# A change to a kernel

A Trainium2 kernel in raw Bass. Each change is traced through the code before it is run; then its result is given, and at the end why.

## The inputs

From the reference program:

~~~python
D_MODEL = 2048
BATCH = 1
SEQ = 256
DEPTH = 2
CHUNK = 64
EPS = 1e-6
D_POOL = D_MODEL // 2
POOL_WINDOWS = (2, 4, 8, 16)
N_POOL_GROUPS = len(POOL_WINDOWS)
POOL_GROUP = D_POOL // N_POOL_GROUPS
D_CONV = D_MODEL // 2
CONV_K = 31
D_AB_IN = D_POOL + 2 * D_CONV
D_SHORT = D_MODEL
SHORT_K = 3
D_FF = 4 * D_MODEL
N_EVEN = (DEPTH + 1) // 2
N_ODD = DEPTH // 2
DEPTH_2 = 1
N_ATT_HEADS = 8
HEAD_DIM = 128
ATT_WIDTH = N_ATT_HEADS * HEAD_DIM
MOBA_BLOCK = 256
MOBA_TOPK = 3
Q_CHUNK = 128
N_SGU_GROUPS = 8
SGU_GROUP_DIM = 128
SGU_WIDTH = N_SGU_GROUPS * SGU_GROUP_DIM
SGU_CHUNK = 128
IN_SPLITS = (ATT_WIDTH, ATT_WIDTH, ATT_WIDTH, ATT_WIDTH,
             SGU_WIDTH, SGU_WIDTH, SGU_WIDTH,
             D_MODEL, D_MODEL)
IN_WIDTH = 4 * ATT_WIDTH + 3 * SGU_WIDTH + 2 * D_MODEL
NEG_INF = -1e30
_drawn_inputs = setup_inputs
def setup_inputs(seed=0):
    out = dict(first_inputs(seed))
    for name, value in second_inputs(seed + 1).items():
        if name != "x":
            out[name + "_2"] = value
    return out
def setup_inputs(seed=0):
    import zlib
    import numpy as np
    out = dict(_drawn_inputs(seed))
    spreads = {}
    factors = {'ffn_pre_g': 2.84,
     'ffn_post_g': 3.299,
     'conv_ln_g': 4.443,
     'conv_ln_b': 5.141,
     'norm_g_2': 8.0,
     'q_norm_g_2': 30.011,
     'k_norm_g_2': 30.722,
     'sgu_norm_g_2': 27.69,
     'b_spatial_2': 5.959}
    for name, (base, spread) in spreads.items():
        noise = np.random.default_rng([zlib.crc32(name.encode()), seed]).standard_normal(out[name].shape)
        drawn = base * np.exp(spread * noise) if base else spread * noise
        out[name] = __import__('jax').numpy.asarray(drawn.astype(out[name].dtype))
    for name, factor in factors.items():
        out[name] = (out[name] * factor).astype(out[name].dtype)
    return out
~~~

## The kernel

This version passes the check below. Parts that the changes do not touch are left out, as marked.

~~~python
import numpy as np
import concourse.bass as bass
from concourse import mybir
from concourse.alu_op_type import AluOpType as ALU
from collections import namedtuple
from contextlib import ExitStack
F32 = mybir.dt.float32
F32R = mybir.dt.float32r
ACT = mybir.ActivationFunctionType
AXIS = mybir.AxisListType
P = 128
TOK = 256
# ... lines 13 to 15 left out
GK = CH // P
# ... lines 17 to 19 left out
CONV_K = 31
# ... lines 21 to 26 left out
HD = 128
HPC = CH // HD
# ... lines 29 to 38 left out
TAP_SLOTS = 2
# ... lines 40 to 43 left out
STEP_K = 2
# ... lines 45 to 48 left out
for _name, _n in (("mix_pre0", 16), ("mix_pre1", 16), ("ffn_pre0", 16), ("ffn_pre1", 16), ("pre2", 16),
                  ("pool_scale", 8), ("conv_b", 8), ("ln_g", 8), ("ln_b", 8), ("b_spatial", 8),
                  ("q_g", 1), ("k_g", 1)):
# ... lines 52 to 64 stand in the diff
C_L0, C_M0, C_L1, C_M1, C_L2 = 0, 14, 62, 78, 126
N_CHUNKS = 160
def up_chunk(layer, b, j):
# ... lines 68 to 70 left out
def chunk_table(t):
# ... lines 72 to 94 left out
    for j in range(NG):
        for k, part in enumerate((1, 2, 0)):
# ... lines 97 to 100 left out
    for r, (part, j) in enumerate(((0, 0), (0, 1), (1, 0), (1, 1), (2, 0), (2, 1), (3, 0), (3, 1), (5, 0), (5, 1),
# ... lines 102 to 134 left out
EARLY_TAPS = 21
DVE_TAPS = []
for _b in (0, 2, 4, 6):
    DVE_TAPS += [(_b, _k) for _k in range(CONV_K)] + [(_b, "join")]
DVE_TAPS += [(7, _k) for _k in range(EARLY_TAPS, CONV_K)] + [(7, "join0"), (7, "join1")]
ACT_TAPS = [(_b, _k) for _b in (1, 3, 5) for _k in range(CONV_K)] + [(7, _k) for _k in range(EARLY_TAPS)]
TAP_FROM, ACT_TAP_TO, DVE_TAP_TO = 11, 55, 58
def taps_at(taps, s, end):
    if not TAP_FROM <= s < end:
        return []
    n, steps = len(taps), end - TAP_FROM
    return taps[n * (s - TAP_FROM) // steps:n * (s + 1 - TAP_FROM) // steps]
def pool_adds(taps):
    last = {1: CONV_K - 1, 3: CONV_K - 1, 5: CONV_K - 1, 7: EARLY_TAPS - 1}
    for b, k in taps:
        if k >= 2 and (k % 2 == 1 or k == last[b]):
            yield b, k // 2
        if k == last[b]:
            yield b, "join"
def pre_fills(p):
    return [("pre", p, 0, tt, h) for tt in range(NT) for h in range(2)] + \
           [("pre", p, g, h) for g in range(1, NG) for h in range(2)]
def turn_order():
    two = range(2)
# ... lines 159 to 165 stand in the diff
    yield from [("ln", tt, h) for tt in two for h in two]
    yield from [("silu", j, h) for j in two for h in two]
    for layer in two:
        yield from pre_fills(1 + 2 * layer)
        yield from [("h", layer, b, j, h) for b in range(NB) for j in two for h in two]
        if layer == 0:
            yield from pre_fills(2)
            for j in range(NG):
                yield from [("cu", j, h) for h in two] + [("bg", j, h) for h in two]
    yield from pre_fills(4)
    yield from [("qk", r, h) for r in range(4) for h in two]
    yield from [("ws", h) for h in two]
    for r in range(8, 14):
        for i in range(8):
            if (r, i) in SGU_AT:
                yield from [("sgu", (r - 11) // 2, tt) for tt in two]
            if (r, i) == (12, 5):
                yield from [("zb", 0, h) for h in two]
            for task, h in att_tasks(PE_ATT_AT, r, i):
                if task == "scores":
                    yield ("sc", h)
                elif task == "values":
                    yield ("av", h)
    yield from [("ao", 0, h) for h in two] + [("zb", 1, h) for h in two] + [("ao", 1, h) for h in two]
    yield from [("merged", g, h) for g in range(NG) for h in two]
def small_banks():
# ... lines 192 to 194 left out
    for key in turn_order():
        if key[0] == "pre" and key[1] > 0 and key[2] in BY_VECTOR:
            continue
        if key[0] not in by_vector or key[1] not in by_vector[key[0]]:
            yield key
class Signal:
    def __init__(self, sem, keys):
        self.sem, self.at, self.said = sem, {k: n + 1 for n, k in enumerate(keys)}, 0
    def of(self, *key):
        return self.at[key]
# ... lines 205 to 208 left out
def build(nc, t):
    ctx = ExitStack()
    with ctx:
        def sbuf(name, cols, dt=F32):
            return ctx.enter_context(nc.sbuf_tensor(name, [P, cols], dt))[:, :]
        def semaphore(name):
            return ctx.enter_context(nc.semaphore(name))
        def signal(name, keys):
            return Signal(semaphore(name), list(keys))
        chunks = chunk_table(t)
        n_steps = [c.nk // STEP_K for c in chunks]
        STAGE = (0, C_M0, C_L1, C_M1, C_L2, N_CHUNKS)
# ... lines 221 to 223 left out
        for first, end in zip(STAGE[:-1], STAGE[1:]):
            rest = first
            if first > 0:
                for half in range(2):
                    SEQ += [(first + n, 2 * half + i) for n in range(3) for i in range(2)]
                for half in range(2, 4):
                    SEQ += [(c, 2 * half + i) for c in (first, first + 1) for i in range(2)]
                SEQ += [(first + 2, i) for i in range(4, 8)]
                rest = first + 3
            while rest < end:
                if rest in (6, 10) or rest in FIRST_DOWN:
                    for half in range(2):
                        SEQ += [(c, 2 * half + i) for c in (rest, rest + 1) for i in range(2)]
# ... lines 237 to 245 left out
        POS = {step: s for s, step in enumerate(SEQ)}
        S0 = [POS[c, 0] for c in range(N_CHUNKS)] + [STEPS]
        S_END = [POS[c, n_steps[c] - 1] + 1 for c in range(N_CHUNKS)]
# ... lines 249 to 265 left out
        par = sbuf("par", N_PAR)
        ident = sbuf("ident", P)
# ... lines 268 to 284 left out
        rows = z_flat[0]
# ... lines 286 to 327 left out
        def par_col(name, k):
            at = (ROWS[name] if name in ROWS else name) + k
            return par[:, at:at + 1]
# ... lines 331 to 342 left out
        par_loaded, first_loaded, pool_w_loaded = (semaphore(n) for n in ("par_loaded", "first_loaded", "pool_w_loaded"))
        gain_loaded, ws_loaded, sgu_loaded, out_written = (
            semaphore(n) for n in ("gain_loaded", "ws_loaded", "sgu_loaded", "out_written"))
        tiles = range(NT)
        two = range(2)
# ... lines 348 to 367 left out
        AUX_N = {k: n for n, k in enumerate(aux)}
        CAST = [k for k in turn_order() if k[0] in ("pre", "mix", "silu", "h", "bg", "ao", "zb", "merged")]
        tile0_done = signal("tile0_done", [(c,) for c in by_token])
# ... lines 371 to 377 stand in the diff
        POOL_ADDS = list(pool_adds(ACT_TAPS))
        tap_made = signal("tap_made", [add for add in POOL_ADDS if add[1] != "join"])
        gate_made = signal("gate_made", [(q, tt) for q in range(4) for tt in tiles])
# ... lines 381 to 424 left out
        top_made = signal("top_made", [(h,) for h in range(HEADS)])
        bias_made = signal("bias_made", [(h,) for h in range(HEADS)])
        inv_made = signal("inv_made", [(h,) for h in range(HEADS)])
# ... lines 428 to 434 stand in the diff
        x_half = signal("x_half", [(p,) for p in range(4)])
        hi_second = signal("hi_second", [(p,) for p in range(1, 5)])
        gained = signal("gained", [(p, n, tt) for p in range(4) for n in range(NG) for tt in tiles])
# ... lines 438 to 447 left out
            took = act_took if evicted_by(c) == "ACT" else dve_took
            return took.sem, took.of(c, tt)
        def aux_done(key):
# ... lines 451 to 458 stand in the diff
                return conv_fed.sem, conv_fed.of(*key)
            said = {"win": pooled_made, "ln": ln_made, "silu": aff_made, "bg": y_made, "sgu": sgu_made, "sc": masked}
            if kind in said:
                return said[kind].sem, said[kind].of(*key[1:])
            return o_made.sem, o_made.of(key[1], 1)
        Z_USES = [("rows",), ("v", 0), ("v", 1), ("v", 2), ("v", 3), ("u", 0), ("p", 0), ("u", 1), ("p", 1), ("n", 0), ("n", 1)]
# ... lines 465 to 472 left out
        for n in range(NG):
            Z_USES += [("ga", n), ("gb", n)]
        Z_N = {k: n for n, k in enumerate(Z_USES)}
# ... lines 476 to 482 stand in the diff
                return c_turned.sem, c_turned.of(*rest)
            if kind == "b":
                return b_turned.sem, b_turned.of(*rest)
            if kind == "ws":
                return ws_turned.sem, ws_turned.of()
            if kind == "qk":
# ... lines 489 to 492 left out
            if kind == "h":
                return turned.sem, turned.of(*rest)
            if kind in by_pe:
                return aux_filled.sem, aux_filled.of(by_pe[kind], *rest, 1)
            if kind == "n":
                return aux_filled.sem, aux_filled.of("silu", 1, 1)
            if kind == "vb_tmp":
                return total_made.sem, total_made.of("vb", *rest)
            if kind == "gelu":
                return gelu_made.sem, gelu_made.of(*rest)
            if kind == "zb_tmp":
                return zb_gated.sem, zb_gated.of(*rest, 1)
            if kind == "ga":
# ... lines 506 to 512 left out
        def aux_bank(*key):
            n = AUX_N[key]
            return bank[4 + (n % (AUX_BANKS - 1) if n < FIRST_FILLS else (n - FIRST_FILLS) % AUX_BANKS)]
# ... lines 516 to 527 left out
        def main_bank(c, tt):
            if c in THIRD:
                return aux_bank("pre", THIRD.index(c) + 1, 0, 0, tt)
# ... lines 531 to 550 left out
        def sync_program(e):
            def load_x(g):
                e.dma_start(x[:, :, g * CH:(g + 1) * CH], x_dram[:, :, g * CH:(g + 1) * CH]).then_inc(x_loaded[g], 16)
            def load_weights(n):
                c, k = load_row[n]
                row = chunks[c].row0 + k * GK * P
# ... lines 557 to 564 left out
                src = w[row:row + GK * P, :].rearrange("(k p) c -> p k c", p=P)
                at_col = 0
                for col, width in pieces:
                    e.dma_start(dst[:, :, at_col:at_col + width], src[:, :, col:col + width]).then_inc(raw_loaded[slot], 16)
                    at_col += width
            def load_rows(n, k):
                c, i = load_row[n]
                row = chunks[c].row0 + (i * GK + k) * P
                dst = w_raw[:, n, k * CH:(k + 1) * CH].rearrange("p (j c) -> p j c", j=2)
                src = chunks[c].w[row:row + P, :].rearrange("p (j c) -> p j c", c=D_POOL)
# ... lines 575 to 580 stand in the diff
                                  ("conv_ln_g", "ln_g"), ("conv_ln_b", "ln_b"), ("q_norm_g_2", "q_g"), ("k_norm_g_2", "k_g")):
                    n = t[name].shape[1] // P
                    e.dma_start(rows[ROWS[key]:ROWS[key] + n, 0:P],
                                t[name].rearrange("l (k p) -> (l k) p", p=P)).then_inc(par_loaded, 16)
# ... lines 585 to 592 stand in the diff
            def load_gain(p):
                src = (t["mix_post_g"][0], t["ffn_post_g"][0], t["mix_post_g"][1], t["ffn_post_g"][1])[p]
                if p == 0:
                    e.wait_ge(aux_filled.sem, aux_filled.of("win", 1, 1))
# ... lines 597 to 626 left out
            for n in range(RAW_SLOTS, LOADS):
# ... lines 628 to 633 left out
                for p, c in enumerate((7, C_M0 + 1, C_L1 + 3, C_M1 + 1)):
# ... lines 635 to 661 left out
        def split_steps(e, stage, one, at):
            first, end = S0[STAGE[stage]], S_END[STAGE[stage + 1] - 1]
            for s in range(first, end - HELD):
                upto = s + AHEAD
                if stage > 0 and s < first + OPEN:
                    upto = min(upto, first + SPLIT_SLOTS - 1)
# ... lines 668 to 670 left out
                yield SEQ[s]
# ... lines 672 to 674 left out
        def split_hi_rows(e, s, k):
            part = slice(k * CH, (k + 1) * CH)
            e.wait_ge(rows_loaded[STEP_K * s + k], 16)
            e.activation(w_hi[:, s, part], raw_step(s)[:, part], ACT.Copy).then_inc(half_hi if k == 0 else hi_made, 1)
        def split_hi(e, s):
# ... lines 680 to 688 left out
            e.activation(w_hi[:, s % SPLIT_SLOTS, :], raw_step(s), ACT.Copy).then_inc(hi_made, 1)
# ... lines 690 to 707 left out
        def step_matmuls(e, c, i, which, done):
# ... lines 709 to 711 left out
            for k in range(STEP_K):
# ... lines 713 to 716 left out
                for tt in which:
                    tok = slice(tt * P, (tt + 1) * P)
                    ps = main_bank(c, tt)
                    first, last = i == 0 and k == 0, i == n - 1 and k == STEP_K - 1
# ... lines 721 to 747 left out
        def matmul_steps(e, stage):
            first, end = S0[STAGE[stage]], S_END[STAGE[stage + 1] - 1]
# ... lines 750 to 754 left out
        def pe_program(e):
            def aux_begin(*key):
                free = aux_free(*key)
                if free is not None:
                    sem, value = free
                    e.wait_ge(sem, value)
                return aux_bank(*key)
            def turn(src, *key, parts=two):
                for h in parts:
# ... lines 764 to 768 left out
                    ins.then_inc(aux_filled(*key, h), 1)
# ... lines 770 to 772 left out
            def turn_tile(p, g, tt):
                for h in two:
# ... lines 775 to 778 left out
                    b4 = aux_begin("pre", p, g, tt, h)
                    for k in two:
                        f = g * CH + (2 * h + k) * P
                        ins = e.transpose(b4[:, k * P:(k + 1) * P], x[:, tt, f:f + P], ident)
                    ins.then_inc(aux_filled("pre", p, g, tt, h), 1)
# ... lines 784 to 804 left out
            def idle_turns(n):
                for _ in range(n):
                    e.transpose(main_bank(1, 1)[:, 0:P], ident, ident)
            e.wait_ge(set_up.sem, set_up.of("ident"))
            idle_turns(12)
            e.wait_ge(first_loaded, 16)
            e.transpose(aux_begin("first")[:, 0:16], first_rows, ident[0:16, 0:16]).then_inc(aux_filled("first"), 1)
            def turn_begun(h):
                e.wait_ge(x_loaded[0] if h else x_begun, 16)
                for k in two:
                    b4 = aux_begin("pre", 0, 0, h, k)
                    for tt in tiles:
                        f = (2 * h + k) * P
                        ins = e.transpose(b4[:, tt * P:(tt + 1) * P], x[:, tt, f:f + P], ident)
                    ins.then_inc(aux_filled("pre", 0, 0, h, k), 1)
            def begun_step(s, between=None):
                hi, lo = halves["A"]
                key = ("pre", 0, s // 2, s % 2)
                for k in two:
# ... lines 824 to 827 left out
                    toks = [(main_bank(0, tt), slice(tt * P, (tt + 1) * P)) for tt in tiles]
# ... lines 829 to 849 left out
            turn_x(0, 2)
            begun_step(3)
            begun_step(4, lambda: turn_x(0, 3, (0,)))
# ... lines 853 to 864 stand in the diff
                    view = aux_begin("vg", q).rearrange("p (k t) -> p k t", k=2)
                    for k in two:
                        for tt in tiles:
                            ins = e.transpose(view[:, k, tt * P:(tt + 1) * P], z[:, z_slot("v", q), tt, k * P:(k + 1) * P], ident)
                    ins.then_inc(aux_filled("vg", q), 1)
                if (c, i) in ((5, 1), (6, 0)):
                    windows(e, aux_begin, c - 5)
                if (c, i) in ((5, 2), (6, 1)):
                    mix_pooled(e, aux_begin, c - 5)
                if (c, i) == (8, 2):
                    e.wait_ge(tap_done.sem, tap_done.of(*DVE_TAPS[-1]))
                    e.wait_ge(tap_added.sem, tap_added.of(*POOL_ADDS[-1]))
                    for tt in tiles:
                        for h in two:
                            b4 = aux_begin("ln", tt, h)
                            for b in range(4):
                                ins = e.transpose(b4[:, b * P:(b + 1) * P], conv_out[:, 4 * h + b, tt * P:(tt + 1) * P], ident)
                            ins.then_inc(aux_filled("ln", tt, h), 1)
# ... lines 883 to 890 left out
            for c, i in matmul_steps(e, 2):
                j, part = divmod(c - C_L1, 3)
# ... lines 893 to 896 left out
            for c, i in matmul_steps(e, 4):
                r = c - C_L2
                if (r, i) in SGU_AT:
# ... lines 900 to 902 left out
                    for tt in tiles:
                        b4 = aux_begin("sgu", j, tt)
                        for k in range(HPC):
                            g = HPC * j + k
                            ins = e.matmul(b4[:, k * HD:(k + 1) * HD], ws_T[:, g, :], vg[:, tt, g * HD:(g + 1) * HD],
                                           start=True, stop=True)
                        ins.then_inc(aux_filled("sgu", j, tt), 1)
# ... lines 910 to 912 left out
                for task, h in att_tasks(PE_ATT_AT, r, i):
                    pe_attention(e, aux_begin, task, h)
            held_steps(N_CHUNKS - 1, (0,))
            held_steps(N_CHUNKS - 1, (1,), step_done)
        def windows(e, aux_begin, j):
# ... lines 918 to 920 left out
            for h in two:
                g = 2 * j + h
                view = aux_begin("win", j, h).rearrange("p (k t) -> p k t", k=2)
                for k in two:
                    f = slice((2 * h + k) * P, (2 * h + k + 1) * P)
# ... lines 926 to 928 left out
                ins.then_inc(aux_filled("win", j, h), 1)
        def mix_pooled(e, aux_begin, j):
            e.wait_ge(pool_w_loaded, 16)
            pooled = z_flat[z_slot("p", j)].rearrange("p (c t) -> p c t", c=GK)
            for h in two:
                g = 2 * j + h
                view = aux_begin("mix", j, h).rearrange("p (k t) -> p k t", k=2)
# ... lines 936 to 940 left out
                ins.then_inc(aux_filled("mix", j, h), 1)
        def pe_attention(e, aux_begin, task, h):
            if task == "scores":
                ps = aux_begin("sc", h)
                e.wait_ge(qk_made.sem, qk_made.of(3, 1))
                e.matmul(ps[:, 0:TOK], q_T[:, h, P:TOK], k_T[:, h, :], start=True, stop=True)
                e.matmul(ps[:, TOK:3 * P], q_T[:, h, 0:P], k_T[:, h, 0:P], start=True,
                         stop=True).then_inc(aux_filled("sc", h), 1)
            elif task == "values":
                b4 = aux_begin("av", h)
# ... lines 951 to 955 left out
                e.matmul(b4[:, HD:2 * HD], both_probs[:, b + 1, :], v_tok[:, 1, c], start=False,
                         stop=True).then_inc(aux_filled("av", h), 1)
        def act_program(e):
# ... lines 959 to 971 left out
            def hi_scaled(buf, kt, gains, *key):
                view = aux_bank(*key).rearrange("p (k t) -> p k t", k=2)
                e.wait_ge(aux_filled.sem, aux_filled.of(*key))
                e.activation(halves[buf][0][:, kt, :], view[:, 0, :], ACT.Copy, scale=gains[0])
                e.activation(halves[buf][0][:, kt + 1, :], view[:, 1, :], ACT.Copy, scale=gains[1]).then_inc(hi_cast(*key), 1)
# ... lines 977 to 991 left out
            def hi_tile(p, g, tt):
                for h in two:
                    b4 = aux_bank("pre", p, g, tt, h)
                    e.wait_ge(aux_filled.sem, aux_filled.of("pre", p, g, tt, h))
                    for k in two:
                        kt = GK * g + 2 * h + k
                        ins = e.activation(halves["A"][0][:, kt, tt * P:(tt + 1) * P], b4[:, k * P:(k + 1) * P],
                                           ACT.Copy, scale=par_col(PRE_COL[p], kt))
                    ins.then_inc(hi_cast("pre", p, g, tt, h), 1)
            def hi_begun(h, k):
                kt = 2 * h + k
                e.wait_ge(aux_filled.sem, aux_filled.of("pre", 0, 0, h, k))
                e.activation(halves["A"][0][:, kt, :], aux_bank("pre", 0, 0, h, k)[:, 0:TOK], ACT.Copy,
                             scale=par_col(FIRST_COL, kt)).then_inc(hi_cast("pre", 0, 0, h, k), 1)
            def hi_plain(buf, group, *key):
                for h in two:
                    view = aux_bank(*key, h).rearrange("p (k t) -> p k t", k=2)
                    kt = GK * group + 2 * h
                    e.wait_ge(aux_filled.sem, aux_filled.of(*key, h))
                    e.activation(halves[buf][0][:, kt:kt + 2, :], view, ACT.Copy).then_inc(hi_cast(*key, h), 1)
# ... lines 1012 to 1026 left out
            def copy_acc(c, n):
                for tt in tiles:
                    wait_chunk(e, c, tt)
                    e.activation(acc[:, tt, n * CH:(n + 1) * CH], main_bank(c, tt), ACT.Copy).then_inc(act_took(c, tt), 1)
# ... lines 1031 to 1048 left out
            e.wait_ge(aux_filled.sem, aux_filled.of("first"))
            e.activation(par[:, FIRST_COL:FIRST_COL + 16], aux_bank("first")[:, 0:16], ACT.Copy).then_inc(par_made("first"), 1)
            e.wait_ge(par_made.sem, par_made.of("first"))
# ... lines 1052 to 1065 left out
            for c, i in split_steps(e, 0, split_hi, at):
# ... lines 1067 to 1069 left out
                if c in (4, 5) and last:
                    to_z(c, ACT.Copy, "u", c - 4)
                if 6 <= c < 10 and last:
                    copy_acc(c, c - 6)
                if c >= 10 and last:
                    squares(0, c - 10, 0)
# ... lines 1076 to 1093 stand in the diff
                    e.wait_ge(sem, value)
                    pooled = z_flat[z_slot("p", j)].rearrange("p (c t) -> p c t", c=GK)
                    for h in two:
                        e.wait_ge(aux_filled.sem, aux_filled.of("win", j, h))
                        e.activation(pooled[:, 2 * h:2 * h + 2, :], aux_bank("win", j, h).rearrange("p (k t) -> p k t", k=2),
                                     ACT.Copy).then_inc(pooled_made(j, h), 1)
# ... lines 1100 to 1116 left out
            for c, i in split_steps(e, 2, split_hi, at):
                j, part = divmod(c - C_L1, 3)
                last = i == n_steps[c] - 1
                if j < NG and last and part == 0:
                    to_z(c, ACT.Copy, "c", j)
                if j < NG and last and part == 2:
                    to_z(c, ACT.Copy, "b", j)
# ... lines 1124 to 1128 left out
                if (c, i) in GATED_AT:
                    j = GATED_AT.index((c, i)) + 1
                    for h in two:
                        kt = GK * (j - 1) + 2 * h
                        e.wait_ge(y_made.sem, y_made.of(j - 1, h))
                        e.activation(halves["B"][0][:, kt:kt + 2, :], short_out[:, 2 * h:2 * h + 2, :],
                                     ACT.Copy).then_inc(hi_cast("bg", j - 1, h), 1)
# ... lines 1136 to 1138 left out
            for c, i in split_steps(e, 4, split_hi, at):
                r = c - C_L2
                if i == n_steps[c] - 1:
                    if r < 4:
                        to_z(c, ACT.Copy, "qk", r)
                        act_square(e, z[:, z_slot("qk", r), :, :], (act_took.sem, act_took.of(c, 1)), "qk", r)
                    elif r < 6:
                        j = r - 4
                        scaled(c, lambda tt: v_tok[:, tt, j * CH:(j + 1) * CH], ACT.Copy,
# ... lines 1148 to 1162 left out
                    elif r < 30 and (r - 14) % 4 < 2:
                        n, part = divmod(r - 14, 4)
                        to_z(c, ACT.Sigmoid, ("ga", "gb")[part], n)
                early(4, c, i)
                for q in range(4):
                    if since(c, i, C_L2 + q) == sum(QK_TURNS[q]):
                        dst, name = ((q_T, "q_g"), (k_T, "k_g"))[q // 2]
                        for h in two:
# ... lines 1171 to 1173 left out
                            e.activation(out, out, ACT.Copy, scale=par_col(name, 0)).then_inc(qk_made(q, h), 1)
# ... lines 1175 to 1184 left out
                if (r, i) == ZB_AT:
                    e.wait_ge(zb_turned.sem, zb_turned.of())
                    for h in two:
                        e.activation(halves["B"][0][:, 3 * GK + 2 * h:3 * GK + 2 * h + 2, :], zb_T[:, 2 * h:2 * h + 2, :],
                                     ACT.Copy).then_inc(hi_cast("zb", 1, h), 1)
# ... lines 1190 to 1196 left out
                if (r, i) in AO_AT:
                    j = AO_AT.index((r, i))
                    e.wait_ge(ao_turned.sem, ao_turned.of(j))
                    for h in two:
                        kt = GK * j + 2 * h
                        e.activation(halves["B"][0][:, kt:kt + 2, :], side_T[j][:, 2 * h:2 * h + 2, :],
                                     ACT.Copy).then_inc(hi_cast("ao", j, h), 1)
                if (r, i) in MERGED_AT:
# ... lines 1205 to 1207 left out
                    for h in two:
                        kt = GK * g + 2 * h
                        e.activation(halves["A"][0][:, kt:kt + 2, :], side_T[g][:, 2 * h:2 * h + 2, :],
                                     ACT.Copy).then_inc(hi_cast("merged", g, h), 1)
# ... lines 1212 to 1254 left out
        def act_silu(e, j):
# ... lines 1256 to 1259 left out
            for h in two:
                kt = GK * (2 + j) + 2 * h
                e.wait_ge(silu_made.sem, silu_made.of(j, h))
                e.activation(halves["B"][0][:, kt:kt + 2, :], silu_parts(h)[0], ACT.Copy).then_inc(hi_cast("silu", j, h), 1)
        def act_mlp(e, at, to_z, copy_acc, squares, early, layer):
            p = 1 + 2 * layer
            for c, i in split_steps(e, p, split_hi, at):
# ... lines 1267 to 1278 left out
                for b in range(NB):
                    for j in two:
                        if POS[c, i] == TURN_AT[layer, b, j] + hidden_steps(b):
                            e.wait_ge(turned.sem, turned.of(layer, b, j))
                            for h in two:
                                kt = GK * ((2 * b + j) % NG) + 2 * h
                                e.activation(halves["B"][0][:, kt:kt + 2, :], h_T[:, 2 * h:2 * h + 2, :],
                                             ACT.Copy).then_inc(hi_cast("h", layer, b, j, h), 1)
        def act_square(e, src, ready, kind, j):
# ... lines 1288 to 1299 left out
            e.activation(out, src, ACT.Square).then_inc(square_made(kind, j), 1)
# ... lines 1301 to 1316 left out
        def dve_program(e):
# ... lines 1318 to 1398 left out
            def update(p, g, tt):
                c = slice(g * CH, (g + 1) * CH)
# ... lines 1401 to 1404 left out
            def update_first(p, tt):
                e.wait_ge(root_made.sem, root_made.of("post", p, tt))
                e.wait_ge(gained.sem, gained.of(p, 0, tt))
                for h in two:
                    c = slice(2 * P * h, 2 * P * (h + 1))
# ... lines 1410 to 1464 left out
            split_to(e, split_lo, at, BEGIN)
            lo_half(0, NG - 1, 1)
            for c, i in split_steps(e, 0, split_lo, at):
# ... lines 1468 to 1476 stand in the diff
                        kt = 4 * j + 2 * h
                        lo_scaled("B", kt, [par_col("pool_scale", kt + k) for k in two], "mix", j, h)
                if c < 4 and i == n_steps[c] - 1:
# ... lines 1480 to 1493 left out
            for c, i in split_steps(e, 2, split_lo, at):
                j, part = divmod(c - C_L1, 3)
# ... lines 1496 to 1535 left out
            for c, i in split_steps(e, 4, split_lo, at):
# ... lines 1537 to 1572 left out
                if 0 <= n < ZB_TURNS:
                    if n == 0:
                        e.wait_ge(zb_gated.sem, zb_gated.of(1, 1))
                        e.wait_ge(aux_filled.sem, aux_filled.of("av", HEADS - 1))
# ... lines 1577 to 1601 left out
                for q in range(4):
                    first_step, steps = QK_TURNS[q]
                    n = since(c, i, C_L2 + q) - first_step
                    if 0 <= n < steps:
                        if n == 0:
                            e.wait_ge(normed.sem, normed.of("qk", q))
                        first = HPC * (q % 2)
# ... lines 1609 to 1611 left out
                for j, (last, steps) in enumerate((((14, 1), 8), ((15, 7), 10))):
                    n = POS[c, i] - (S0[C_L2 + last[0]] + last[1] + 1 - steps)
                    if 0 <= n < steps:
                        if n == 0:
                            e.wait_ge(o_made.sem, o_made.of(HPC * j + HPC - 1, 1))
                            e.wait_ge(aux_filled.sem, aux_filled.of("sgu", 1, 1))
# ... lines 1618 to 1657 left out
        def dve_tap(e, b, k):
            out, n = conv_out[:, b, :], tap_done.of(b, k)
            if k == "join":
                e.wait_ge(tap_done.sem, tap_done.of(b, CONV_K - 1))
# ... lines 1662 to 1669 left out
            first = 0 if b < 7 else EARLY_TAPS
            src, w, sums = conv_in[:, b, k:k + TOK], par_col(COL_CONV, 8 * k + b), tap_sums[(k - first) % 2]
            if k == first:
                e.wait_ge(conv_fed.sem, conv_fed.of("vg", b // 2))
            if k < first + 2 and b > 0:
# ... lines 1675 to 1677 left out
            elif k < first + 2:
                e.tensor_scalar(sums, src, w, None, ALU.mult).then_inc(tap_done(b, k), 1)
            else:
                e.wait_ge(tap_done.sem, tap_done.of(b, k - 2))
                e.scalar_tensor_tensor(out if b < 7 and k == CONV_K - 1 else sums, src, w, sums, ALU.mult,
                                       ALU.add).then_inc(tap_done(b, k), 1)
        def dve_norm(e, mean):
            def stats(tt, h):
                e.wait_ge(aux_filled.sem, aux_filled.of("ln", tt, h))
                e.bn_stats(cols(12, "ln", tt)[:, 6 * h:6 * h + 6], aux_bank("ln", tt, h)).then_inc(ln_stats(tt, h), 1)
# ... lines 1688 to 1705 left out
        def dve_silu(e, j):
            for h in two:
                a = silu_parts(h)[0]
                view = aux_bank("silu", j, h).rearrange("p (k t) -> p k t", k=2)
                e.wait_ge(aux_filled.sem, aux_filled.of("silu", j, h))
# ... lines 1711 to 1725 left out
        def turn_blocks(e, src, dst, n, steps=TURN_STEPS):
            for m in range(16 * n // steps, 16 * (n + 1) // steps):
                tok, feat = (slice(32 * q, 32 * q + 32) for q in divmod(m, 4))
# ... lines 1729 to 1734 stand in the diff
                if (b, j) != (0, 0):
                    before = (b, j - 1) if j > 0 else (b - 1, 1)
                    e.wait_ge(lo_cast.sem, lo_cast.of("h", layer, *before, 1))
# ... lines 1738 to 1768 left out
        def short_conv(e, j, h):
            if h == 0:
                e.wait_ge(lo_cast.sem, lo_cast.of("bg", j - 1, 1) if j > 0 else lo_cast.of("h", 0, NB - 1, 1, 1))
                e.wait_ge(set_up.sem, set_up.of("spad"))
                e.wait_ge(c_turned.sem, c_turned.of(j))
            for k in range(SHORT_K):
                for b in (2 * h, 2 * h + 1):
                    src, out = short_in[:, b, k:k + TOK], short_out[:, b, :]
                    w = par_col(COL_SHORT, k * (D // P) + GK * j + b)
# ... lines 1778 to 1798 left out
        def dve_proj(e, r):
            n, part = divmod(r - 14, 4)
            c = C_L2 + r
            s = z_slot(("ga", "gb")[part - 2], n)
            for tt in tiles:
# ... lines 1804 to 1806 left out
                if part == 2:
                    e.wait_ge(aux_filled.sem, aux_filled.of("sc", HEADS - 1))
# ... lines 1809 to 1811 left out
        def dve_out(e, c, tt):
            g = c - C_L2 - 30
            sl = slice(g * CH, (g + 1) * CH)
            wait_chunk(e, c, tt)
            e.tensor_tensor(x[:, tt, sl], main_bank(c, tt), x[:, tt, sl], ALU.add).then_inc(dve_took(c, tt), 1)
        def dve_head_sums(e, mean, kind, j):
            sums = cols(NT * HPC, "headsums", kind, j)
            e.wait_ge(square_made.sem, square_made.of(kind, j))
            e.reduce_sum(sums.rearrange("p (t h) -> p t h", t=NT),
                         (qk_squares if kind == "qk" else z[:, z_slot("vb_tmp", j), :, :]).rearrange(
                             "p t (h c) -> p t h c", h=HPC),
                         axis=AXIS.X).then_inc(total_made(kind, j), 1)
            e.wait_ge(total_made.sem, total_made.of(kind, j))
            mean(sums, HD, kind, j)
        def dve_head_scale(e, src, kind, j):
            factors = cols(NT * HPC, "root", kind, j)
            e.wait_ge(root_made.sem, root_made.of(kind, j))
# ... lines 1829 to 1832 left out
            ins.then_inc(normed(kind, j), 1)
        def dve_sgu(e, j, tt):
            u, b4 = z_slot("ub", j), aux_bank("sgu", j, tt)
            e.wait_ge(gelu_made.sem, gelu_made.of(10 + 2 * j))
            e.wait_ge(aux_filled.sem, aux_filled.of("sgu", j, tt))
# ... lines 1838 to 1842 left out
        def turn_probs(e, pair, n):
            if n == 0:
                e.wait_ge(exp_made.sem, exp_made.of(2 * pair + 1))
                if pair > 0:
                    e.wait_ge(aux_filled.sem, aux_filled.of("av", 2 * pair - 1))
            for m in range(16 * n // PAIR_TURNS, 16 * (n + 1) // PAIR_TURNS):
                here, there = (slice(32 * q, 32 * q + 32) for q in divmod(m, 4))
# ... lines 1850 to 1852 left out
        def dve_attention(e, task, h):
# ... lines 1854 to 1858 left out
            if task == "scores":
                top = cols(2, "top", h)
                e.wait_ge(set_up.sem, set_up.of("mask2"))
                e.wait_ge(aux_filled.sem, aux_filled.of("sc", h))
                if h >= 2:
                    e.wait_ge(probs_made.sem, probs_made.of(h // 2 - 1))
                e.tensor_tensor(s, aux_bank("sc", h)[:, 0:3 * P], mask, ALU.add).then_inc(masked(h), 1)
# ... lines 1866 to 1873 left out
            elif task == "values":
                c = slice(h * HD, (h + 1) * HD)
                e.wait_ge(aux_filled.sem, aux_filled.of("av", h))
                e.wait_ge(inv_made.sem, inv_made.of(h))
                for n in two:
                    e.scalar_tensor_tensor(att[:, n, c], aux_bank("av", h)[:, n * HD:(n + 1) * HD],
                                           cols(2, "inv", h)[:, n:n + 1], att[:, n, c], ALU.mult, ALU.mult).then_inc(o_made(h, n), 1)
        def pool_program(e):
# ... lines 1882 to 1885 left out
            def gain(p, n, tt):
                out, c = acc[:, tt, n * CH:(n + 1) * CH], slice(n * CH, (n + 1) * CH)
# ... lines 1888 to 1913 left out
            e.memset(ident, 0.0).then_inc(set_up("ident0"), 1)
            e.wait_ge(set_up.sem, set_up.of("ident0"))
            e.affine_select(out=ident, in_=ident, compare_op=ALU.not_equal, fill=1.0, base=0, pattern=[[-1, P]],
                            channel_multiplier=1).then_inc(set_up("ident"), 1)
            e.memset(neg_half, -0.5).then_inc(set_up("half"), 1)
            e.memset(mask, 0.0).then_inc(set_up("mask0"), 1)
            e.wait_ge(set_up.sem, set_up.of("mask0"))
            for n in (1, 2):
                v = mask[:, n * P:(n + 1) * P]
# ... lines 1923 to 1928 stand in the diff
                    ins = e.memset(v, 1.0 / w)
                    ins.then_inc(band_steps, 1)
                    said += 1
# ... lines 1932 to 1945 left out
                    e.tensor_tensor(v[:, 0:P], v[:, 0:P], ident, ALU.subtract).then_inc(band_made, 1)
            e.wait_ge(set_up.sem, set_up.of("half"))
# ... lines 1948 to 1956 left out
            e.memset(short_in[:, :, 0:SPAD], 0.0).then_inc(set_up("spad"), 1)
# ... lines 1958 to 1967 left out
            for j in two:
                root(NT * HPC, "root", "vb", j)
                row = sgu_row.unsqueeze(1).to_broadcast([P, HPC, HD])
                e.wait_ge(normed.sem, normed.of("vb", j))
                for tt in tiles:
                    v3 = vg[:, tt, j * CH:(j + 1) * CH].rearrange("p (h c) -> p h c", h=HPC)
                    e.tensor_tensor(v3, v3, row, ALU.mult).then_inc(vg_made(j, tt), 1)
# ... lines 1975 to 1987 left out
        def pool_add(e, b, m):
# ... lines 1989 to 1995 left out
            taps = tap_slots[(tap_made.of(b, m) - 1) % TAP_SLOTS]
            if (b, 2 * m + 1) in ACT_TAPS:
                both = conv_out[:, b:9:8 - b, :]
                e.tensor_tensor(both, both, taps.rearrange("p (k t) -> p k t", k=2), ALU.add).then_inc(tap_added(b, m), 1)
            else:
                e.tensor_tensor(out, out, taps[:, 0:TOK], ALU.add).then_inc(tap_added(b, m), 1)
# ... lines 2002 to 2042 left out
~~~

## The check

Each version is built for the chip and then run in the instruction-level simulator with its race detector on. The run must end, and the outputs must be finite and agree with the reference within bounds. A version can fail by a data race, a semaphore race, a deadlock, NaN or inf, wrong values, a read of memory that it has not written, or a refusal by the build. The simulator fills memory that was never written with NaN and refuses most reads of bytes that still belong to an earlier tile.

## Change 1, to the kernel above

~~~diff
--- before.py
+++ after.py
@@ -52,13 +52,12 @@
     ROWS[_name] = _at
     _at += _n
 N_ROWS = _at
-CONV_ROWS = CONV_K * 1024 // P // 2
+CONV_ROWS = (P, CONV_K * 1024 // P - P)
 SHORT_ROWS = SHORT_K * D // P
-COL_CONV = N_ROWS
-COL_SHORT = COL_CONV + 2 * CONV_ROWS
-FIRST_COL = COL_SHORT + SHORT_ROWS
+COL_CONV = P
+COL_SHORT = 3 * P
+FIRST_COL = 4 * P
 N_PAR = FIRST_COL + 16
-ROW_BLOCKS = (N_ROWS, CONV_ROWS, CONV_ROWS, SHORT_ROWS)
 PRE_COL = (FIRST_COL, ROWS["ffn_pre0"], ROWS["mix_pre1"], ROWS["ffn_pre1"], ROWS["pre2"])
 Chunk = namedtuple("Chunk", "w row0 nk col0 buf group0 halves by_token")
 QUARTER = 256
@@ -159,7 +158,6 @@
     yield from [("first",)]
     yield from [("pre", 0, 0, h, k) for h in two for k in two]
     yield from [("pre", 0, g, h) for g in range(1, NG) for h in two]
-    yield from [("rows",)]
     yield from [("vg", q) for q in range(4)]
     for j in two:
         yield from [("win", j, h) for h in two] + [("mix", j, h) for h in two]
@@ -371,7 +369,7 @@
         aux_filled = signal("aux_filled", aux)
         act_took = signal("act_took", [(c, tt) for c in range(N_CHUNKS) if evicted_by(c) == "ACT" for tt in tiles])
         sum_made = signal("sum_made", [(p, n, tt) for p in range(4) for n in range(NG) for tt in tiles])
-        par_made = signal("par_made", [("first",)] + [("rows", b) for b in range(4)])
+        par_made = signal("par_made", [("first",)] + [("rows", n) for n in two])
         hi_cast = signal("hi_cast", CAST)
         stat_made = signal("stat_made", [(p, tt) for p in range(5) for tt in tiles])
         conv_fed = signal("conv_fed", [("vg", q) for q in range(4)])
@@ -428,7 +426,7 @@
         o_made = signal("o_made", [(h, n) for h in range(HEADS) for n in two])
         out_made = dve_took
         last_half = semaphore("last_half")
-        set_up = signal("set_up", [("ident0",), ("ident",), ("half",), ("mask0",), ("mask1",), ("mask2",), ("pad",), ("spad",)])
+        set_up = signal("set_up", [("ident0",), ("ident",), ("half",), ("mask0",), ("mask1",), ("mask2",), ("pad",), ("rows", 0), ("rows", 1), ("spad",)])
         band_made = semaphore("band_made")
         root_made = signal("root_made", ROOTS)
         tap_added = signal("tap_added", POOL_ADDS)
@@ -451,8 +449,6 @@
             kind = key[0]
             if kind == "first":
                 return par_made.sem, par_made.of("first")
-            if kind == "rows":
-                return par_made.sem, par_made.of("rows", 3)
             if kind in ("pre", "mix", "zb", "merged"):
                 return lo_cast.sem, lo_cast.of(*key)
             if kind == "vg":
@@ -476,7 +472,7 @@
         def z_done(key):
             kind, rest = key[0], key[1:]
             if kind == "rows":
-                return aux_filled.sem, aux_filled.of("rows")
+                return par_made.sem, par_made.of("rows", 1)
             if kind == "v":
                 return aux_filled.sem, aux_filled.of("vg", *rest)
             if kind == "c":
@@ -575,6 +571,7 @@
                 first, col = divmod(chunks[c].col0, D_POOL)
                 e.dma_start(dst, src[:, first:first + 2, col:col + QUARTER]).then_inc(rows_loaded[n * GK + k], 16)
             def load_params():
+                e.wait_ge(set_up.sem, set_up.of("rows", 1))
                 e.dma_start(rows[0:32, 0:P], t["mix_pre_g"].rearrange("l (k p) -> (l k) p", p=P)).then_inc(par_loaded, 16)
                 e.dma_start(rows[32:64, 0:P], t["ffn_pre_g"].rearrange("l (k p) -> (l k) p", p=P)).then_inc(par_loaded, 16)
                 for name, key in (("norm_g_2", "pre2"), ("pool_scale", "pool_scale"), ("conv_b", "conv_b"),
@@ -585,8 +582,8 @@
                 e.dma_start(rows[ROWS["b_spatial"]:ROWS["b_spatial"] + 8, 0:P], t["b_spatial_2"][0, :, :]).then_inc(par_loaded, 16)
                 taps = t["conv_w"].rearrange("l k (b p) -> (l k b) p", p=P)
                 for h in two:
-                    e.dma_start(rows[0:CONV_ROWS, (1 + h) * P:(2 + h) * P],
-                                taps[h * CONV_ROWS:(h + 1) * CONV_ROWS, :]).then_inc(par_loaded, 16)
+                    e.dma_start(rows[0:CONV_ROWS[h], (1 + h) * P:(2 + h) * P],
+                                taps[h * P:h * P + CONV_ROWS[h], :]).then_inc(par_loaded, 16)
                 e.dma_start(rows[0:SHORT_ROWS, 3 * P:4 * P],
                             t["sc_conv_w"].rearrange("l k (b p) -> (l k b) p", p=P)).then_inc(par_loaded, 16)
                 e.dma_start(sgu_row, t["sgu_norm_g_2"].to_broadcast([P, HD])).then_inc(sgu_loaded, 16)
@@ -853,12 +850,6 @@
             turn_x(0, 3, (1,))
             begun_step(5)
             for c, i in matmul_steps(e, 0):
-                if (c, i) == (0, 6):
-                    e.wait_ge(par_loaded, 16 * 13)
-                    b4 = aux_begin("rows")
-                    for b, n in enumerate(ROW_BLOCKS):
-                        ins = e.transpose(b4[:, b * P:b * P + n], rows[0:n, b * P:(b + 1) * P], ident[0:n, 0:n])
-                    ins.then_inc(aux_filled("rows"), 1)
                 if 1 <= c <= 4 and i == 2:
                     q = c - 1
                     e.wait_ge(dve_took.sem, dve_took.of(q, 1))
@@ -1076,18 +1067,13 @@
                     squares(0, c - 10, 1)
                 if (c, i) == (0, 6):
                     statistics(0)
-                    e.wait_ge(aux_filled.sem, aux_filled.of("rows"))
-                    col = 0
-                    for b, n in enumerate(ROW_BLOCKS):
-                        e.activation(par[:, col:col + n], aux_bank("rows")[:, b * P:b * P + n],
-                                     ACT.Copy).then_inc(par_made("rows", b), 1)
-                        col += n
                 if 1 <= c <= 4 and i == 2:
                     q = c - 1
                     e.wait_ge(set_up.sem, set_up.of("pad"))
                     e.wait_ge(aux_filled.sem, aux_filled.of("vg", q))
                     e.activation(conv_in[:, 2 * q:2 * q + 2, PAD:], aux_bank("vg", q).rearrange("p (k t) -> p k t", k=2),
                                  ACT.Copy).then_inc(conv_fed("vg", q), 1)
+                    e.wait_ge(par_made.sem, par_made.of("rows", 1))
                 if (c, i) in ((5, 1), (6, 0)):
                     j = c - 5
                     sem, value = z_free("p", j)
@@ -1468,9 +1454,12 @@
                 if c >= 10 and i == n_steps[c] - 1:
                     finish_last(0, c - 10)
                 if (c, i) == (0, 6):
+                    e.wait_ge(par_loaded, 16 * 13)
+                    turn_rows(e, 0)
                     statistics(0)
-                if (c, i) == (0, 7):
-                    e.wait_ge(par_made.sem, par_made.of("rows", 3))
+                if (c, i) == (1, 2):
+                    turn_rows(e, 1)
+                    e.wait_ge(par_made.sem, par_made.of("rows", 1))
                 if (c, i) in ((5, 2), (6, 1)):
                     j = c - 5
                     for h in two:
@@ -1729,6 +1718,13 @@
                 ins = e.transpose(dst[feat, :, :].rearrange("p k (t c) -> p t k c", t=NT)[:, :, :, tok],
                                   src[tok, :, :].rearrange("p t (k c) -> p t k c", k=GK)[:, :, :, feat])
             return ins
+        def turn_rows(e, n):
+            blocks = 4 - n
+            for m in range(8 * n, 8 * n + 8):
+                row, col = (slice(32 * q, 32 * q + 32) for q in divmod(m, 4))
+                ins = e.transpose(par[col, 0:blocks * P].rearrange("p (k r) -> p k r", k=blocks)[:, :, row],
+                                  rows[row, 0:blocks * P].rearrange("p (k c) -> p k c", k=blocks)[:, :, col])
+            ins.then_inc(par_made("rows", n), 1)
         def turn_hidden(e, layer, b, j, n):
             if n == 0:
                 e.wait_ge(squared.sem, squared.of(layer, b, j, 1))
@@ -1923,6 +1919,8 @@
                 e.affine_select(out=v, in_=v, compare_op=ALU.is_ge, fill=-1e30, base=0, pattern=[[-1, P]],
                                 channel_multiplier=1).then_inc(set_up(f"mask{n}"), 1)
             e.memset(conv_in[:, :, 0:PAD], 0.0).then_inc(set_up("pad"), 1)
+            e.memset(rows[96:P, 0:3 * P], 0.0).then_inc(set_up("rows", 0), 1)
+            e.memset(rows[32:64, 3 * P:4 * P], 0.0).then_inc(set_up("rows", 1), 1)
             said = 0
             for g, w in enumerate(WINDOWS):
                 for v, width, edge in ((band0[:, g, 0:reach(g)], reach(g), True), (band1[:, g, :], P, False)):
~~~

### Trace

1. The hunks in order.
- Constants: `CONV_ROWS` becomes (128, 120); `COL_CONV` 128, `COL_SHORT` 384, `FIRST_COL` 512, `N_PAR` 528; `ROW_BLOCKS` goes.
- `turn_order` loses `("rows",)`: one key fewer in `aux`, `AUX_N`, `aux_filled`.
- `par_made` keys: first=1, rows0=2, rows1=3.
- `set_up` gains `("rows",0)`=8 and `("rows",1)`=9; spad=10.
- `aux_done` loses "rows"; `z_done("rows")` becomes `par_made >= 3`.
- `load_params` waits `set_up >= 9`; tap loads are 128 and 120 rows.
- TensorE's row transposes and ScalarE's four copies into `par` go.
- ScalarE gains `par_made >= 3` after each `conv_fed`.
- VectorE runs `turn_rows(e, 0)` at (0,6), `turn_rows(e, 1)` at (1,2), then waits `par_made >= 3`.
- GpSimd gains two memsets of `rows`.

2. Layout. N_ROWS = 5·16 + 5·8 + 2 = 122, at most 128. Taps: 31·1024/128 = 248 = 128 + 120. Tap row 8k+b lands at `par` column 128 + 8k + b, the last at 375, as `par_col(COL_CONV, 8 * k + b)` reads it. Short rows: 3·2048/128 = 48, columns 384..431. The loads number 2 + 7 + 1 + 2 + 1 = 13, matching `16 * 13`.

3. `turn_rows` by hand. n=0: blocks 4, m=0..7, row quadrants 0 and 1, col 0..3; m=0 reads `rows[0:32]` columns k·128+0..31 and writes `par[0:32]` columns k·128+0..31; m=7 reads partitions 32..63, columns k·128+96..127, and writes partitions 96..127, columns k·128+32..63. n=1: blocks 3, m=8..15, row quadrants 2 and 3, columns below 384. Each `par[p, k·128+r]` receives `rows[r, k·128+p]`. Block 3 gets r=0..63, covering the 48 short rows. The Trainium skill, "VectorE: DVE Perf Modes", gives the DVE transpose as 32×32 blocks into SBUF; every operand here is 32 partitions from a quadrant start, 32 columns per k, fp32 in SBUF, single input. Legal and correctly indexed.

4. Is every byte read written? Block 0: loads fill rows 0..121, the memset `rows[96:P, 0:3 * P]` fills 122..127. Block 1: 128 rows loaded. Block 2: rows 0..119 loaded, 120..127 memset. Block 3: rows 0..47 loaded, 48..63 from `rows[32:64, 3 * P:4 * P]`; rows 64 and up are not read, as n=1 stops at column 384. No unwritten read.

5. Memsets against loads. Both overlap loaded rows (96..121, 96..127, 96..119, 32..47). `e.wait_ge(set_up.sem, set_up.of("rows", 1))` stands before the first load; only GpSimd increments `set_up`, in key order pad, rows0, rows1, spad, so the value 9 needs both memsets complete. VectorE reads after `par_loaded >= 208`, which follows them. The memsets sit behind no wait other than on `set_up` itself in the printed lines, so the stall of the sync queue ends. Whether anything else uses `z_flat[0]` earlier: "rows" is the first of `Z_USES`.

6. `par_made` now has two incrementing engines. ScalarE raises it to 1 with the "first" copy and waits `par_made >= 1`. Could VectorE's rows0 increment meet that wait? VectorE reaches (0,6) after `lo_half(0, NG - 1, 1)` and `split_lo` steps, which pair with ScalarE's hi casts; those follow ScalarE's own wait. The waits themselves (lines 690–707, 1318–1398) are left out, as is any VectorE wait on "first". On the printed order of programs the increment comes after. No printed line waits for the value 2. The value 3 needs all three increments.

7. Does `par_made >= 3` cover all sixteen transposes? Only the last of each eight carries the increment. The Trainium skill, "PSUM — Partial Sum Buffer", states that the VectorE queue is strict FIFO and that an engine-attached increment fires on completion. The sixteen outputs are disjoint, and none reads another's output, so no same-engine wait is needed among them. Columns 512..527 from ScalarE are apart.

8. Readers of `par`, VectorE. `par` is complete at (1,2) instead of (0,7). Taps start at step `TAP_FROM` = 11. Chunk 0 has steps up to 7, since (0,6) and (0,7) exist; stage 0 has no opening interleave and pairing starts at chunk 6, so POS[1,0]=8 and POS[1,2]=10. The wait `par_made >= 3` at step 10 precedes step 11. `split_steps` hands steps to `at` on left-out lines 668–670; if `at` runs with the current s, the first tap (0,0) at s=11 follows the wait. It also waits on `conv_fed("vg",0)`. `pool_scale` is read at (5,2), later. `FIRST_COL` reads before then touch only columns 512 up.

9. Readers of `par`, ScalarE. Before, ScalarE wrote `par` itself; now the added wait at (1,2), step 10, stands after `conv_fed("vg",0)` and ahead of its first tap at step 11. All later `par_col` scales follow it. GpSimd's `pool_add` depends on `tap_made`, which ScalarE raises after that wait; lines 1989–1995 are left out.

10. Cycle at (1,2)? ScalarE waits on VectorE's `turn_rows(e, 1)`. VectorE reaches it after its `split_lo` up to about 10 + AHEAD, each needing `hi_made` of the same step; ScalarE runs the same `split_steps` bound before its own (1,2) body, so those are issued before it blocks. Slot release needs TensorE steps below 10, and TensorE's `vg` fill waits on `dve_took(0,1)`, given at VectorE's (1,last-of-earlier) position. Correction: the printed line is `dve_took.of(q, 1)` with q=0 at (1,2), chunk 0, evicted at `c < 4 and i == n_steps[c] - 1`, step 7, before step 10. Nothing VectorE needs before step 10 lies behind ScalarE's new wait.

11. Removed waits. TensorE drops `par_loaded >= 208` and `aux_begin("rows")`; it no longer reads `rows`. ScalarE drops `aux_filled("rows")`. The slot of `rows` is now released by `par_made >= 3`, after the last reader. Its next user is a "v" eviction. With few z slots this could be ("v",0) at step 7, waiting on VectorE's step 10; the slot count is left out, but `rows = z_flat[0]` and ("v",0) is use 1, and `side`-by-side uses such as ga/gb need at least two slots. With two slots the reuse is ("v",1), at step 15, after step 10. No self-wait.

12. Bank rotation. Every key after the "pre" fills moves down one index in `AUX_N`; banks and `aux_free` derive from it. `FIRST_FILLS` is defined on left-out lines, so whether the boundary between the two rotations moves cannot be formed here. `set_up` values come by name.

13. Space. `par` grows from 434 to 528 columns, 376 bytes per partition; the total cannot be formed.

14. Weighing. No fault follows from the printed lines. The riskiest new access is the taps' read of `par` columns 128..375 at step 11, closed by `e.wait_ge(par_made.sem, par_made.of("rows", 1))` at (1,2) on both VectorE and ScalarE. Next is the wait `par_made >= 1` with a second incrementer, ordered through the casts. The forecast is a pass.

Verdict before the run: it passes the check (chance of passing: 70 in 100).

### Result

The version failed with a data race.

~~~text
RaceCondition: Serialization hazard (Pool instruction with Q7 core 6 writing SBUF partitions 96-111 then Pool instruction with Q7 core 0 writing SBUF partitions 96-111): the earlier instruction is Pool instruction #12 and engine Pool is only synchronized with Pool instructions through #9 when the current instruction issues; two Q7 cores both reading, or both writing, the same 16 SBUF partitions at the same time can corrupt data and hang the Pool engine (seen on trn2 hardware). Make the Pool engine wait for the earlier instruction's completion before it issues the current one.
Earlier instruction:
I-9883 :  PL Memset out=[dt.float32@conv_in_set:[[2288, 128], [286, 8], [1, 30]]] mode=Const constant=0  update:S[set_up]++1
Current instruction:
I-9884 :  PL Memset out=[dt.float32@z_set+294912:[[3072, 32], [1, 384]]] mode=Const constant=0  update:S[set_up]++1
~~~

## Trying a fix

The message sets the earlier instruction, #12, the `pad` memset of `conv_in` over 128 partitions, against the current one, `e.memset(rows[96:P, 0:3 * P], 0.0)`. Q7 cores are counted from an operand's start partition, 16 partitions each: core 6 zeroes 96-111 in `pad`, core 0 in the new memset. Pool has waited only through #9, so both may write there at once. The change brought in both offset memsets. `rows[32:64, 3 * P:4 * P]` has the same slip: core 0 takes 32-47, core 2's share in `pad`. The band memset that follows, `band0[:, g, 0:reach(g)]`, starts at 0 again and would meet both. The repair must order these pairs or keep one core per partition group. Starting both memsets at partition 0 does the latter at every boundary, without waits.

~~~diff
--- before.py
+++ after.py
@@ -1920,6 +1920,6 @@
                                 channel_multiplier=1).then_inc(set_up(f"mask{n}"), 1)
             e.memset(conv_in[:, :, 0:PAD], 0.0).then_inc(set_up("pad"), 1)
-            e.memset(rows[96:P, 0:3 * P], 0.0).then_inc(set_up("rows", 0), 1)
-            e.memset(rows[32:64, 3 * P:4 * P], 0.0).then_inc(set_up("rows", 1), 1)
+            e.memset(rows[:, 0:3 * P], 0.0).then_inc(set_up("rows", 0), 1)
+            e.memset(rows[:, 3 * P:4 * P], 0.0).then_inc(set_up("rows", 1), 1)
             said = 0
             for g, w in enumerate(WINDOWS):
~~~

Every partition group keeps its own core from `pad` through both memsets into the bands. The wider zeros cover all 512 columns that `turn_rows` reads, lie in `rows` alone, and precede every load through `set_up >= 9`. Semaphore counts and space stay unchanged. What remains is a second fault hidden by this early stop: the two engines incrementing `par_made`, slot reuse of `z_flat[0]`, or the aux rotation on left-out lines. A pass is likelier. Chance of passing: 79 in 100.

The patched version passed the check.

The pass confirms that the two memsets' offset starts were the fault; the patched version was not run on a chip. It cures it: each Q7 core keeps its own partitions, with no wait added. It gives up only the narrow spans. The mend of the second memset was not tested alone. Waits on `set_up.of("pad")` before the two memsets and on `set_up.of("rows", 1)` before the bands would be another place.

## Why change 1 failed

Two Q7 cores must not both read, or both write, the same 16 partitions unordered, even in different tensors. That rule comes from the message; the Trainium skill, "GPSIMD Engine Reference", adds that consecutive Pool instructions are no barrier between cores. In the passing kernel a full span of partitions likely protected the unwaited pad memset. The message reports that the hazard can corrupt data and hang the engine, seen on trn2.

The trace in hindsight. Step 5, "Memsets against loads", set the two new memsets only against the DMAs and the VectorE reads. It noted that "the memsets sit behind no wait other than on `set_up` itself", but used that only to rule out a stall. No step compared them with the Pool instruction in front. The unchecked assumption was that GpSimd writes to different tensors need no order. The print shows the difference: the neighbour spans `:` in partitions, the new lines start at 96 and 32, and no wait on `set_up.of("pad")` stands between them. Step 14 is false where it says that no fault follows from the printed lines: both memsets, the `pad` memset and the missing wait are printed. It also picked the wrong riskiest access.

The counts of steps 2 and 13 hold. Step 11's finding of no self-wait stands.

To carry over. When a change adds a GpSimd compute instruction, compare the start partitions of its operands with those of the Pool compute instructions before and after it that no wait orders against it. Where the starts differ and both instructions read, or both write, the same 16-partition group, in any tensor, different Q7 cores may serve that group, and program order does not order the cores.
